# A change to a kernel

A Trainium2 kernel in Tile. Each change is traced through the code before it is run; then its result is given, and at the end why.

## The inputs

From the reference program:

~~~python
D_MODEL = 1024
BATCH = 1
SEQ = 1024
DEPTH = 1
GRID_W = 64
CTX_LEN = 256
MLSTM_HEADS = 4
MLSTM_DH = 128
MLSTM_W = MLSTM_HEADS * MLSTM_DH
MLSTM_CHUNK = 64
QK_CONV = 3
N_GATES = 4 * MLSTM_HEADS
ATTN_HEADS = 8
KV_HEADS = 2
ATTN_DH = 64
ATTN_W = ATTN_HEADS * ATTN_DH
KV_W = KV_HEADS * ATTN_DH
GQA_GROUP = ATTN_HEADS // KV_HEADS
WINDOW = 128
ATTN_BLOCK = 128
ROPE_BASE = 10000.0
ROPE_AXIS_PAIRS = ATTN_DH // 4
MIX_W = MLSTM_W + ATTN_W
IN_SPLITS = (2 * MLSTM_W, 3 * MLSTM_W, 4 * MLSTM_W, 4 * MLSTM_W + N_GATES,
             4 * MLSTM_W + N_GATES + ATTN_W, 4 * MLSTM_W + N_GATES + ATTN_W + KV_W)
IN_COLS = 4 * MLSTM_W + N_GATES + ATTN_W + 2 * KV_W
D_FF = 2816
FFN_CONV = 3
EPS = 1e-6
POOL_WINDOWS = (2, 4, 8, 16)
POOL_GROUP = D_MODEL // 8
POOL_WIDTH = len(POOL_WINDOWS) * POOL_GROUP
DIL_PAIRS = ((128, 1), (512, 4), (2048, 16))
DIL_HEADS_PER_GROUP = 4
DIL_HEADS = len(DIL_PAIRS) * DIL_HEADS_PER_GROUP
DIL_HEAD_DIM = 64
REL_BUCKETS = 32
def setup_inputs(seed=0):
    out = dict(first_inputs(seed))
    for name, value in second_inputs(seed + 1).items():
        if name != "x":
            out[name + "_2"] = value
    return out
def setup_inputs(seed=0):
    import zlib
    import numpy as np
    out = dict(_drawn_inputs(seed))
    spreads = {}
    factors = {'ctx': 2.746,
     'norm_mix': 8.0,
     'norm_ffn': 7.132,
     'qk_conv_b': 64.0,
     'mlstm_norm': 8.0,
     'attn_sink': 8.0,
     'ffn_conv_b': 8.0,
     'attn_norm_g_2': 4.157,
     'pool_scale_2': 6.547,
     's5_a_re_2': 64.0,
     's5_a_im_2': 28.352,
     's5_log_dt_2': 30.144,
     's5_b_re_2': 40.448,
     's5_b_im_2': 39.688,
     's5_c_re_2': 40.776,
     's5_c_im_2': 39.776,
     'ffn_norm_g_2': 13.094,
     'final_norm_g_2': 8.019,
     'rel_bias_2': 3.092}
    for name, (base, spread) in spreads.items():
        noise = np.random.default_rng([zlib.crc32(name.encode()), seed]).standard_normal(out[name].shape)
        drawn = base * np.exp(spread * noise) if base else spread * noise
        out[name] = jnp.asarray(drawn.astype(out[name].dtype))
    for name, factor in factors.items():
        out[name] = (out[name] * factor).astype(out[name].dtype)
    return out
~~~

## The kernel

This version passes the check below. Parts that the changes do not touch are left out, as marked.

~~~python
import math
from contextlib import ExitStack
import numpy as np
import concourse.bass as bass
import concourse.tile as tile
from concourse import mybir
F32 = mybir.dt.float32
F32R = mybir.dt.float32r
BF16 = mybir.dt.bfloat16
AF = mybir.ActivationFunctionType
ALU = mybir.AluOpType
AX = mybir.AxisListType
PSUM = bass.MemoryType.PSUM
DRAM = bass.MemoryType.DRAM
P = 128
D = 1024
T = 1024
KC = D // P
SLOT = 8 * 129
NCTX = 256
# ... lines 21 to 70 left out
    cos = np.zeros((P, T), np.float32)
    sin = np.zeros((P, T), np.float32)
    for p in range(P):
        d = p % 64
        ax, half, i = d // 32, (d % 32) // 16, d % 16
        ang = ((r if ax == 0 else c) * inv[i]).astype(np.float32)
        cos[p] = np.cos(ang)
        sin[p] = np.sin(ang) * (-1.0 if half == 0 else 1.0)
# ... lines 79 to 106 left out
def layout(i):
    A = {}
# ... lines 109 to 116 left out
    W = 512
    o = 0
    qm, km, vm, om = (w_in[:, j * W : (j + 1) * W] for j in range(4))
# ... lines 120 to 122 left out
    qa = w_in[:, o : o + 512]
    o += 512
    ka = w_in[:, o : o + 128]
    va = w_in[:, o + 128 : o + 256]
    A["w_tm"] = np.ascontiguousarray(np.concatenate([vm, va, gates], 1).reshape(KC, P, 656))
    perm = [h for j in range(4) for h in (j, j + 4)]
    qa = qa.reshape(D, 8, 64)[:, perm].reshape(D, 512)
    A["w_fm1"] = fm(np.concatenate([km, qm, om, qa, ka], 1))
    A["gate_b"] = np.ascontiguousarray(i["gate_b"].reshape(1, 16))
    cw = i["qk_conv_w"][0]
# ... lines 133 to 214 left out
class Kern:
    def __init__(self, ctx, tc, A, OUT, dbg):
        self.ctx, self.tc, self.nc, self.A, self.OUT, self.dbg = ctx, tc, tc.nc, A, OUT, dbg
        self.n = 0
# ... lines 219 to 225 stand in the diff
        self.dp = pool("dp", 1, space=DRAM)
    def nm(self, s):
        self.n += 1
        return f"{s}_{self.n}"
    def big(self, name="t", dt=F32):
        return self.slot(name, dt)[:, 0:T]
    def slot(self, name="t", dt=F32):
        return self.s4.tile([P, SLOT], dt, tag="s4", name=self.nm(name))
    def small(self, w, name="c", bufs=None):
        return self.sm.tile([P, w], F32, tag=f"sm{w}", name=self.nm(name), bufs=bufs or 4)
    def pmm(self):
        return self.mm.tile([P, T], F32, tag="mm", name=self.nm("mm"))
    def pax(self, w=512):
        return self.ax.tile([P, w], F32, tag="ax", name=self.nm("ax"))
    def c(self, name):
        o, w = CONST_W[name]
        return self.const[:, o : o + w]
    def smc(self, name, j):
        o, w = SM[name]
        return self.smalls[:, o + j : o + j + 1]
    def setup(self):
        nc, cp, A = self.nc, self.cp, self.A
# ... lines 248 to 254 left out
        self.identb = cp.tile([P, P], BF16, name="identb")
        nc.vector.tensor_copy(self.identb, self.c("ident"))
    def load_w(self, src, kw):
        nc = self.nc
        w = self.wp.tile([P, kw], F32, tag="w", name=self.nm("w"), bufs=3)
        nc.sync.dma_start(w, src)
        hi = self.wp.tile([P, kw], F32R, tag="wh", name=self.nm("wh"))
        lo = self.wp.tile([P, kw], F32R, tag="wl", name=self.nm("wl"))
        nc.scalar.activation(hi, w, AF.Copy)
        nc.vector.tensor_tensor(lo, w, hi.bitcast(F32), ALU.subtract)
        return hi, lo
    def gemm(self, hi, lo, targets, first=True, last=True, k0=0):
        nc = self.nc
        n = len(targets[0][1])
        for k in range(n):
            wh = hi[:, (k0 + k) * P : (k0 + k + 1) * P]
            wl = lo[:, (k0 + k) * P : (k0 + k + 1) * P]
            s = first and k == 0
            e = last and k == n - 1
            for ps, xh, xl in targets:
                nc.tensor.matmul(ps, lhsT=wh, rhs=xh[k], start=s, stop=False)
            for ps, xh, xl in targets:
                nc.tensor.matmul(ps, lhsT=wh, rhs=xl[k], start=False, stop=False)
            for ps, xh, xl in targets:
                nc.tensor.matmul(ps, lhsT=wl, rhs=xh[k], start=False, stop=e)
    def xtargets(self, ps, xh, xl):
        return [
            (ps[:, h * 512 : (h + 1) * 512], [t[:, h * 512 : (h + 1) * 512] for t in xh], [t[:, h * 512 : (h + 1) * 512] for t in xl])
            for h in range(2)
        ]
    def split(self, src, hi, lo, scale=None):
        nc = self.nc
        if scale is None:
            nc.scalar.activation(hi, src, AF.Copy)
            nc.vector.tensor_tensor(lo, src, hi.bitcast(F32), ALU.subtract)
        else:
            nc.scalar.activation(hi, src, AF.Copy, scale=scale)
            nc.vector.scalar_tensor_tensor(lo, src, scale, hi.bitcast(F32), ALU.mult, ALU.subtract)
# ... lines 293 to 301 left out
        for _ in range(3):
# ... lines 303 to 305 left out
    def sumsq(self, acc, x, first, g=None, w=T):
        nc = self.nc
        kw = {} if g is None else {"scale": g}
        if first:
            nc.scalar.activation(acc[:, :w], x, AF.Square, **kw)
        else:
            sq = self.big("sq")
            nc.scalar.activation(sq[:, :w], x, AF.Square, **kw)
            nc.vector.tensor_tensor(acc[:, :w], acc[:, :w], sq[:, :w], ALU.add)
# ... lines 315 to 317 left out
        ps = self.pax(2 * nb)
# ... lines 319 to 337 left out
    def rstd(self, acc, ntok):
        nc = self.nc
        nb = ntok // P
        v, y = self.small(nb, "v"), self.small(nb, "y")
        nc.vector.tensor_scalar(v, self.colsum(acc, ntok), 1.0 / D, EPS, ALU.mult, ALU.add)
        self.rsqrt(y, v, nb)
        return self.bcast(y, ntok)
# ... lines 345 to 356 left out
    def norm_split(self, x, r, g, s, hi, lo, w):
        nc = self.nc
        t = self.big("nt")
        nc.vector.tensor_tensor(t[:, :w], x, r, ALU.mult)
        h = self.big("nh")
        if s is None:
            nc.scalar.activation(h[:, :w], t[:, :w], AF.Copy, scale=g)
        else:
            nc.scalar.activation(h[:, :w], t[:, :w], AF.Identity, scale=g, bias=s)
        nc.scalar.activation(hi, h[:, :w], AF.Copy)
        nc.vector.tensor_tensor(lo, h[:, :w], hi.bitcast(F32), ALU.subtract)
    def dump(self, name, ap):
        if self.dbg and name in self.dbg:
            self.nc.sync.dma_start(self.dbg[name], ap)
    def ada_setup(self):
        nc, A = self.nc, self.A
        self.csil = []
        for n in ("c", "c_ctx"):
            t = self.big(n)
            nc.sync.dma_start(t, A[n].partition_broadcast(P) if A[n].ndim == 1 else A[n][0].partition_broadcast(P))
            s = self.big(n + "s")
            nc.scalar.activation(s, t, AF.Silu)
            self.csil.append(s)
        self.badaT = self.cp.tile([P, 48], F32, name="badaT")
        nc.sync.dma_start(self.badaT, A["b_ada"])
        for a in (8, 32):
# ... lines 383 to 408 stand in the diff
            nc.sync.dma_start(
# ... lines 410 to 445 stand in the diff
        nc.vector.memset(G, 0.0)
        vx, va = [], []
        for b in range(5):
# ... lines 449 to 455 stand in the diff
                w = self.wp.tile([P, nk * cw], F32, tag="w", name=self.nm("wt"), bufs=3)
                nc.sync.dma_start(w.rearrange("p (k c) -> p k c", k=nk), A["w_tm"][k0 : k0 + nk, :, c0 : c0 + cw].rearrange("k p c -> p k c"))
                hi, lo = self.slot("wth", F32R)[:, : nk * cw], self.slot("wtl", F32R)[:, : nk * cw]
                self.split(w, hi, lo)
                wth += [hi[:, j * cw : (j + 1) * cw] for j in range(nk)]
                wtl += [lo[:, j * cw : (j + 1) * cw] for j in range(nk)]
            for b in range(10):
                ps = self.pax()
                pa = ps[:, :cw]
                for k in range(KC):
# ... lines 466 to 476 left out
                v = ep.tile([P, P], F32, tag="va", name=self.nm("va"), bufs=10)
# ... lines 478 to 480 left out
                for d, i in ((0, b), (1, ib)):
                    nc.vector.tensor_tensor(
                        G[:, :, d, i, :],
                        ps[:, 256 + 8 * d : 264 + 8 * d].rearrange("p (g h) -> p g h", g=2),
# ... lines 485 to 570 stand in the diff
            nc.sync.dma_start(t, A["xT"][m * P : (m + 1) * P, :])
            hi, lo = self.load_w(A["w_out"][m], D)
            ps = self.pmm()
            self.gemm(hi, lo, self.xtargets(ps, yh, yl))
            nc.vector.scalar_tensor_tensor(t, ps, self.adaT[:, 16 + m : 17 + m], t, ALU.mult, ALU.add)
            xs.append(t)
# ... lines 577 to 582 stand in the diff
        kx = [self.big("k0x"), self.big("k1x")]
        for v in range(2):
            nc.gpsimd.memset(kx[v], 0.0)
            nc.sync.dma_start(kx[v][64 * v : 64 * v + 64, :], kd[64 * v : 64 * v + 64, :])
        kc = (kc0, kc1)
        q = []
        for j in range(4):
# ... lines 590 to 599 stand in the diff
            W = nk * P
            tq = slice(n * P, (n + 1) * P)
            pv = self.pax()
            for v in range(2):
                mx, den = self.small(4, "mx"), self.small(4, "den")
                ss = []
                for j in range(4):
                    ps = self.pmm()
                    nc.tensor.matmul(ps[:, 0:256], lhsT=q[j][:, tq], rhs=kc[v], start=True, stop=True)
# ... lines 609 to 615 stand in the diff
                        mask = self.const[:, o : o + 768].rearrange("p (a c) -> p a c", a=2)[:, :, 0:256]
                        sw, pw = (t.rearrange("p (a c) -> p a c", a=2) for t in (sw, pw))
                    nc.vector.tensor_tensor_reduce(sw, pw, mask, 1.0, -3e38, ALU.add, ALU.max, mx[:, j : j + 1])
# ... lines 619 to 631 left out
                for k in range(nk):
# ... lines 633 to 635 left out
                    t = self.sm.tile([P, 512], F32, tag="it", name=self.nm("pt"), bufs=2)
                    if k % 2:
                        nc.vector.tensor_copy(t, pt)
                    else:
                        nc.scalar.activation(t, pt, AF.Copy)
# ... lines 641 to 649 stand in the diff
        nc.vector.scalar_tensor_tensor(y[:, 1:w], ps[:, 0 : w - 1], self.smc(wn + "0", j), y[:, 1:w], ALU.mult, ALU.add)
        nc.vector.scalar_tensor_tensor(y[:, 0 : w - 1], ps[:, 1:w], self.smc(wn + "2", j), y[:, 0 : w - 1], ALU.mult, ALU.add)
    def mlstm(self, ep, km, kc, qm, vx, so, G):
        nc = self.nc
        ID, ones = self.c("ident"), self.ones
        t128 = lambda n: ep.tile([P, P], F32, tag="t_" + n, name=self.nm(n))
# ... lines 656 to 658 left out
        e, lf = t128("br"), t128("lf")
# ... lines 660 to 666 left out
        b, cums = t128("b"), t128("cums")
# ... lines 668 to 688 left out
        pm = self.pax(64)
# ... lines 690 to 693 left out
        M = t128("M")
        nc.vector.tensor_tensor_scan(M, br, self.c("wmask")[:, 0:P], m0c, ALU.max, ALU.add)
        Mn = t128("Mn")
# ... lines 697 to 702 left out
        emt, wst, ast, m0b = t128("emt"), t128("wst"), t128("ast"), t128("m0b")
        nc.vector.tensor_tensor(emt, cums, q[:, 0:128], ALU.add)
        nc.scalar.activation(emt, emt, AF.Exp, scale=-1.0)
        nc.vector.tensor_copy(m0b, q[:, 128:256])
        nc.vector.tensor_tensor(wst, b, q[:, 256:384], ALU.subtract)
        nc.scalar.activation(wst, wst, AF.Exp)
# ... lines 709 to 727 stand in the diff
                nc.tensor.transpose(kT[n // 4][:, (n % 4) * P : (n % 4 + 1) * P], src, ID)
# ... lines 729 to 748 left out
            for d in range(2):
                S = self.slot("st").rearrange("p (n e) -> p n e", n=8)
                prev = None
                for i0 in range(0, 9, 3):
                    pp = self.pax()
# ... lines 754 to 757 left out
                    for i in range(i0, i0 + 3):
# ... lines 759 to 763 left out
                        else:
                            dst = S[:, i - 1, :]
# ... lines 766 to 772 left out
            for half in range(2):
# ... lines 774 to 777 left out
                for d in range(2):
                    pd = self.pax()
                    for j in range(4):
                        c = col(d, blk(d, half * 4 + j + 2), h)
                        nc.tensor.matmul(
# ... lines 783 to 787 left out
                            skip_group_check=True,
                        )
                    it = self.sm.tile([P, 512], F32, tag="it", name=self.nm("it"), bufs=2)
                    dt = self.sm.tile([P, 512], F32, tag="dt", name=self.nm("dt"), bufs=2)
# ... lines 792 to 798 stand in the diff
                    sl = slice(half * 512, half * 512 + 512)
                    nc.vector.scalar_tensor_tensor(PT[d][:, sl], ps, sc, dt, ALU.mult, ALU.mult)
                    nc.vector.tensor_tensor(QI[d][:, sl], qm[h][:, sl], it, ALU.mult)
# ... lines 802 to 827 left out
                            nc.vector.scalar_tensor_tensor(t, o, r, t, ALU.mult, ALU.add)
# ... lines 829 to 835 stand in the diff
            nc.vector.tensor_reduce(out=v, in_=sq.rearrange("p (n e) -> p n e", n=8), op=ALU.add, axis=AX.X)
            nc.vector.tensor_scalar(v, v, 1.0 / 128, EPS, ALU.mult, ALU.add)
            y = self.small(8, "hy")
# ... lines 839 to 842 left out
            for half in range(2):
                pt = self.pax()
                for j in range(4):
                    n = half * 4 + j
# ... lines 847 to 857 stand in the diff
            for k in range(KC):
                self.sumsq(acc, xs[k], k == 0)
            r = self.rstd(acc, T)
            hh, hl = [], []
# ... lines 862 to 866 left out
            j0 = 0
            for pn in PIECES1:
                gh, gl = [], []
                for j in range(j0, j0 + pn):
# ... lines 871 to 874 left out
                    pv = self.pmm()
                    self.gemm(hi, lo, self.xtargets(pv, hh, hl))
                    y = tmp("y")
                    c = lambda i: cw[:, i * 22 + j : i * 22 + j + 1]
                    nc.scalar.activation(y, pa, AF.Identity, scale=c(1), bias=c(3))
                    nc.vector.scalar_tensor_tensor(y[:, 1:T], pa[:, 0 : T - 1], c(0), y[:, 1:T], ALU.mult, ALU.add)
# ... lines 881 to 887 stand in the diff
                for m in range(KC):
                    hi, lo = self.load_w(A["w_down"][m, :, j0 * P : (j0 + pn) * P], pn * P)
                    ps = self.pmm()
                    self.gemm(hi, lo, self.xtargets(ps, gh, gl))
# ... lines 892 to 896 left out
    def block2_norm(self, xs):
        nc, A = self.nc, self.A
        acc, accg = self.big("acc"), self.big("accg")
# ... lines 900 to 905 left out
        self.xh, self.xl, self.xd = [], [], []
# ... lines 907 to 922 left out
        per = T // cw
# ... lines 924 to 938 left out
    def spill(self, name, t):
        d = self.dp.tile([P, T], F32, name=self.nm(name), tag=self.nm(name))
        self.nc.sync.dma_start(d, t)
        return d
    def stick(self):
        nc, tc, A = self.nc, self.tc, self.A
        out = []
        with tc.tile_pool(name="sb", bufs=1) as fp:
# ... lines 947 to 980 left out
            for h in range(4):
                q, k = qk[h]
                o = self.big("osb")
                for Q in range(2):
                    po = self.pax()
                    S = half("S")
# ... lines 987 to 1018 left out
    def dilated(self):
        nc, tc, A = self.nc, self.tc, self.A
        ID = self.c("ident")
        out = []
        with tc.tile_pool(name="dl", bufs=1) as fp:
# ... lines 1024 to 1031 left out
            for g, dil in enumerate((1, 4, 8)):
# ... lines 1033 to 1067 left out
                for m in range(4):
# ... lines 1069 to 1071 left out
                    pv = ps.rearrange("p (l s) -> p l s", s=dil)
# ... lines 1073 to 1088 left out
                nt = [self.big("num") for _ in range(2)]
                for n in range(8):
                    prev = n > 0 if g == 0 else (n % 2 == 1 if g == 1 else False)
# ... lines 1092 to 1098 stand in the diff
                        ps = self.pax()
# ... lines 1100 to 1111 left out
                    for c in range(c0, 256, P):
                        pp = self.pax()
# ... lines 1114 to 1121 left out
                    pv = self.pax(256)
# ... lines 1123 to 1188 left out
    def s5(self):
        nc, tc, A = self.nc, self.tc, self.A
        ID = self.c("ident")
        V, G = nc.vector, nc.gpsimd
        out = []
        with tc.tile_pool(name="s5", bufs=1) as fp:
# ... lines 1195 to 1320 left out
            KD = self.dp.tile([32, 16, 240], F32, name=self.nm("KD"), tag="KD")
            zz = self.big("zz")
            G.memset(zz, 0.0)
            for j in range(4):
                nc.sync.dma_start(KD.rearrange("g c k -> (g c) k")[j * 128 : (j + 1) * 128, 0:112], zz[:, 0:112])
            yh, yl = [], []
            for q in range(4):
                gs = slice(8 * q, 8 * q + 8)
                v8 = lambda x: x.rearrange("p (g c) -> p g c", g=8)
                CL = fp.tile([P, 8, 9, 16], F32, tag="CL", name=self.nm("CL"))
                CT = fp.tile([P, 8, 9, 16], F32, tag="CT", name=self.nm("CT"))
                b4 = lambda x: x.unsqueeze(2).to_broadcast([P, 8, 9, 16])
                l4 = lambda x: x[:, gs, :].unsqueeze(3).to_broadcast([P, 8, 9, 16])
# ... lines 1334 to 1404 left out
                S = v8(self.big("S"))
# ... lines 1406 to 1429 left out
                nc.scalar.activation(Yg.rearrange("p k (g c) -> p g k c", g=8), Y, AF.Gelu_apprx_tanh)
                pm = self.pmm()
                for tau in range(8):
                    nc.tensor.transpose(pm[:, tau * P : (tau + 1) * P], Yg[:, tau, :], ID)
                hi, lo = self.big("y5h", F32R), self.big("y5l", F32R)
                nv = lambda x: x.rearrange("p (c k) -> p k c", k=8)
                pv = pm.rearrange("p (k c) -> p k c", k=8)
                nc.scalar.activation(nv(hi), pv, AF.Copy)
                V.tensor_tensor(nv(lo), pv, nv(hi).bitcast(F32), ALU.subtract)
                yh.append(hi)
                yl.append(lo)
            for m in range(4):
                ps = []
                for j in (m, 4 + m):
                    hi, lo = self.load_w(A["w_glu"][j], 512)
                    p = self.pmm()
# ... lines 1446 to 1454 left out
    def pool(self):
        nc, tc, A = self.nc, self.tc, self.A
        out = []
        with tc.tile_pool(name="po", bufs=1) as fp:
            rec = fp.tile([P, 16], F32, name="rec")
            nc.sync.dma_start(rec, A["pool_rec"])
            wp = fp.tile([P, 4, P], F32, name="pw")
            nc.sync.dma_start(wp, A["pool_w"].rearrange("g c d -> c g d"))
            for g in range(4):
                hi, lo = self.load_w(A["w_pool"][g], D)
                ps = self.pmm()
                self.gemm(hi, lo, self.xtargets(ps, self.xh, self.xl))
                u = self.big("u")
                nc.scalar.activation(u, ps, AF.Copy)
                s = u
                for e in range(g + 1):
                    k = 1 << e
                    n = self.big("ws")
                    nc.vector.tensor_tensor(n[:, k:T], s[:, k:T], s[:, 0 : T - k], ALU.add)
                    nc.vector.tensor_copy(n[:, 0:k], s[:, 0:k])
                    s = n
                w = 2 << g
                p = self.big("p")
                nc.vector.tensor_tensor(p[:, 0:w], s[:, 0:w], rec[:, 0:w], ALU.mult)
                nc.vector.tensor_tensor(p[:, 0:w], p[:, 0:w], u[:, 0:w], ALU.subtract)
                nc.vector.scalar_tensor_tensor(p[:, w:T], s[:, w:T], 1.0 / w, u[:, w:T], ALU.mult, ALU.subtract)
                py = self.pmm()
                for c in range(2):
                    nc.tensor.matmul(py[:, c * 512 : (c + 1) * 512], lhsT=wp[:, g, :], rhs=p[:, c * 512 : (c + 1) * 512], start=True, stop=True)
                y = self.big("yp")
                nc.scalar.activation(y, py, AF.Copy, scale=self.smc("pool_scale", g))
                self.dump(f"ypool{g}", y)
                out.append(self.spill("yp", y))
        return out
    def merge(self, ys):
        nc, tc, A = self.nc, self.tc, self.A
        mg = []
        for b in range(4):
            yh, yl = [], []
            for d in ys[b]:
# ... lines 1495 to 1497 left out
                self.split(t, hi, lo, scale=0.5 if b == 3 else None)
                yh.append(hi)
                yl.append(lo)
            for m in range(KC):
                hi, lo = self.load_w(A["w_gate"][b, m], D)
                pg = self.pmm()
                self.gemm(hi, lo, self.xtargets(pg, self.xh, self.xl))
                g = self.big("g")
                nc.scalar.activation(g, pg, AF.Tanh, scale=0.5)
                kw = len(yh) * P
                hi, lo = self.load_w(A[f"w_br{b}"][m], kw)
                pb = self.pmm()
                self.gemm(hi, lo, self.xtargets(pb, yh, yl))
                if b == 0:
                    t = self.big("mg")
                    nc.vector.scalar_tensor_tensor(t, g, 1.0, pb, ALU.add, ALU.mult)
                    mg.append(t)
                else:
                    nc.vector.scalar_tensor_tensor(g, g, 1.0, pb, ALU.add, ALU.mult)
                    nc.gpsimd.tensor_tensor(mg[m], mg[m], g, ALU.add)
        mh, ml = [], []
        for m in range(KC):
            self.dump(f"mg{m}", mg[m])
            hi, lo = self.big("mh", F32R), self.big("ml", F32R)
            self.split(mg[m], hi, lo, scale=0.5)
            mh.append(hi)
            ml.append(lo)
        xs = []
        for m in range(KC):
            t = self.big("x")
            nc.sync.dma_start(t, self.xd[m])
            hi, lo = self.load_w(A["w_out2"][m], D)
            ps = self.pmm()
            self.gemm(hi, lo, self.xtargets(ps, mh, ml))
# ... lines 1532 to 1535 left out
    def block2_ffn(self, xs):
        nc, tc, A = self.nc, self.tc, self.A
        acc = self.big("acc")
# ... lines 1539 to 1541 left out
        hh, hl = [], []
# ... lines 1543 to 1547 left out
        with tc.tile_pool(name="f2", bufs=1) as fp:
            j0 = 0
            for pn in PIECES1:
                gh, gl = [], []
                for j in range(j0, j0 + pn):
                    hi, lo = self.load_w(A["w_up2"][j], D)
                    pa = self.pmm()
                    self.gemm(hi, lo, self.xtargets(pa, hh, hl))
# ... lines 1556 to 1565 stand in the diff
                for m in range(KC):
                    hi, lo = self.load_w(A["w_down2"][m, :, j0 * P : (j0 + pn) * P], pn * P)
                    ps = self.pmm()
                    self.gemm(hi, lo, self.xtargets(ps, gh, gl))
                    nc.vector.tensor_tensor(xs[m], ps, xs[m], ALU.add)
                j0 += pn
        acc = self.big("acc")
# ... lines 1573 to 1578 left out
def build(nc, tc, A, OUT, dbg=None):
    with ExitStack() as ctx:
        K = Kern(ctx, tc, A, OUT, dbg)
        K.setup()
        xs = K.block1_mix()
        K.block1_ffn(xs)
        K.block2_norm(xs)
        ys = {}
        ys[2] = K.stick()
        ys[1] = K.dilated()
        ys[3] = K.s5()
        ys[0] = K.pool()
        xs = K.merge(ys)
        K.block2_ffn(xs)
def kernel(**inputs):
    import concourse.bacc as bacc
    from concourse.bass_utils import run_bass_kernel_spmd
    arrays = layout({n: np.asarray(v) for n, v in inputs.items()})
    nc = bacc.Bacc("TRN2", target_bir_lowering=False, num_devices=1)
    A, maps = {}, {}
    for n, a in arrays.items():
        maps[f"in_{n}_dram"] = a
        A[n] = nc.dram_tensor(f"in_{n}_dram", a.shape, mybir.dt.from_np(a.dtype), kind="ExternalInput").ap()
# ... lines 1602 to 1606 left out
~~~

## The check

Each version is built for the chip and then run in the instruction-level simulator with its race detector on. The run must end, and the outputs must be finite and agree with the reference within bounds. A version can fail by a data race, a semaphore race, a deadlock, NaN or inf, wrong values, a read of memory that it has not written, or a refusal by the build. The simulator fills memory that was never written with NaN and refuses most reads of bytes that still belong to an earlier tile. Tile gives a tile its slot at its first write; tiles of one tag take their slots in the order in which the code first writes them, while other ready work may be reordered; a deadlock over slots is found when the kernel is built.

## Change 1, to the kernel above

~~~diff
--- before.py
+++ after.py
@@ -219,7 +219,7 @@
         pool = lambda name, bufs, **k: ctx.enter_context(tc.tile_pool(name=name, bufs=bufs, **k))
         self.cp = pool("cp", 1)
         self.wp = pool("wp", 2)
-        self.s4 = pool("s4", 34)
+        self.s4 = pool("s4", 31)
         self.sm = pool("sm", 3)
         self.mm = pool("mm", 2, space=PSUM)
         self.ax = pool("ax", 4, space=PSUM)
@@ -383,26 +383,73 @@
             nc.vector.tensor_scalar(self.badaT[:, a : a + 8], self.badaT[:, a : a + 8], 1.0, None, ALU.add)
         self.adaT = self.cp.tile([P, 48], F32, name="adaT")
         self.adaC = self.cp.tile([P, 16], F32, name="adaC")
-    def ada_cols(self, mt, which):
+    def ada_cols(self, mt, ctx=False):
         nc = self.nc
         w = self.wp.tile([P, D], F32, tag="w", name=self.nm("wa"), bufs=3)
         nc.sync.dma_start(w, self.A["w_ada"][mt])
-        for i in which:
-            dst = (self.adaT, self.adaC)[i]
-            junk = self.sm.tile([P, D], BF16, tag="junk", name=self.nm("junk"), bufs=1)
-            nc.vector.tensor_tensor_reduce(
-                junk, w, self.csil[i], 1.0, self.badaT[:, mt : mt + 1], ALU.mult, ALU.add, dst[:, mt : mt + 1]
-            )
+        junk = self.sm.tile([P, D], BF16, tag="junk", name=self.nm("junk"), bufs=1)
+        nc.vector.tensor_tensor_reduce(
+            junk, w, self.csil[0], 1.0, self.badaT[:, mt : mt + 1], ALU.mult, ALU.add, self.adaT[:, mt : mt + 1]
+        )
+        if ctx:
+            t = self.big("wac")
+            nc.gpsimd.tensor_tensor(t, w, self.csil[1], ALU.mult)
+            s = self.small(1, "ac")
+            nc.scalar.activation(t, t, AF.Copy, accum_out=s)
+            nc.vector.tensor_tensor(self.adaC[:, mt : mt + 1], s, self.badaT[:, mt : mt + 1], ALU.add)
     def block1_mix(self):
         nc, tc, A = self.nc, self.tc, self.A
         ex = ExitStack()
         ep = ex.enter_context(tc.tile_pool(name="b1", bufs=1))
-        self.ada_setup()
         xs = []
         for k in range(KC):
             t = self.big("x")
             nc.sync.dma_start(t, A["xT"][k * P : (k + 1) * P, :])
             xs.append(t)
+        self.ada_setup()
+        acc = self.big("acc")
+        for k in range(KC):
+            self.sumsq(acc, xs[k], k == 0)
+        rx = self.rstd(acc, T)
+        gmix = lambda t, k: nc.vector.tensor_tensor(t[:, 8 + k : 9 + k], t[:, 8 + k : 9 + k], self.smc("norm_mix", k), ALU.mult)
+        hh, hl = [], []
+        for k in range(KC):
+            self.ada_cols(k, True)
+            self.ada_cols(8 + k, True)
+            gmix(self.adaT, k)
+            hi, lo = self.big("hh", F32R), self.big("hl", F32R)
+            self.norm_split(xs[k], rx, self.adaT[:, 8 + k : 9 + k], self.adaT[:, k : k + 1], hi, lo, T)
+            hh.append(hi)
+            hl.append(lo)
+        spill = {}
+        cos, sin = self.big("cos"), self.big("sin")
+        def project(m, ch=None, cl=None):
+            hi, lo = self.load_w(A["w_fm1"][m], D)
+            ps = self.pmm()
+            tg = self.xtargets(ps, hh, hl)
+            pc = None
+            if ch:
+                pc = self.pax()[:, :NCTX]
+                tg.append((pc, ch, cl))
+            self.gemm(hi, lo, tg)
+            return ps, pc
+        def rope(ps):
+            s, r = self.big("ro"), self.big("rot")
+            nc.vector.stream_shuffle(r, ps, mask=[(j + 16) % 32 for j in range(32)])
+            nc.vector.tensor_tensor(s, ps, cos, ALU.mult)
+            nc.vector.tensor_tensor(r, r, sin, ALU.mult)
+            nc.vector.tensor_tensor(s, s, r, ALU.add)
+            return s
+        def silu_conv(y, ps, w, j):
+            self.conv3(y, ps, w, "cw", "cb", j)
+            nc.scalar.activation(y, y, AF.Silu)
+        for m in (8, 9, 10, 11):
+            ps, _ = project(m)
+            s = self.big("so")
+            nc.scalar.activation(s, ps, AF.Sigmoid)
+            spill[m] = self.spill("so", s)
+        nc.sync.dma_start(cos, A["rcos"])
+        nc.sync.dma_start(sin, A["rsin"])
         cx = []
         for j in range(2):
             t = self.big("cx")
@@ -410,36 +457,31 @@
                 t.rearrange("p (k t) -> p k t", k=4), A["ctxT"][j * 512 : (j + 1) * 512, :].rearrange("(k p) t -> p k t", p=P)
             )
             cx += [t[:, k * NCTX : (k + 1) * NCTX] for k in range(4)]
-        ax_, ac_ = self.big("ax"), self.big("ac")
+        ac = self.big("ac")
         for k in range(KC):
-            self.sumsq(ax_, xs[k], k == 0)
-        rx = self.rstd(ax_, T)
-        for k in range(KC):
-            self.sumsq(ac_, cx[k], k == 0, w=NCTX)
-        rc = self.rstd(ac_, NCTX)
-        for k in range(KC):
-            self.ada_cols(k, (0, 1))
-            self.ada_cols(8 + k, (0, 1))
-            for t in (self.adaT, self.adaC):
-                nc.vector.tensor_tensor(t[:, 8 + k : 9 + k], t[:, 8 + k : 9 + k], self.smc("norm_mix", k), ALU.mult)
-        self.dump("ada", self.adaT[:, 0:16])
-        hh, hl, ch, cl = [], [], [], []
+            self.sumsq(ac, cx[k], k == 0, w=NCTX)
+        rc = self.rstd(ac, NCTX)
+        ch, cl = [], []
         cht = [self.big("ch", F32R) for _ in range(2)]
         clt = [self.big("cl", F32R) for _ in range(2)]
         for k in range(KC):
-            hi, lo = self.big("hh", F32R), self.big("hl", F32R)
-            self.norm_split(xs[k], rx, self.adaT[:, 8 + k : 9 + k], self.adaT[:, k : k + 1], hi, lo, T)
-            hh.append(hi)
-            hl.append(lo)
+            gmix(self.adaC, k)
             sl = slice((k % 4) * NCTX, (k % 4 + 1) * NCTX)
             hi, lo = cht[k // 4][:, sl], clt[k // 4][:, sl]
             self.norm_split(cx[k], rc, self.adaC[:, 8 + k : 9 + k], self.adaC[:, k : k + 1], hi, lo, NCTX)
             ch.append(hi)
             cl.append(lo)
-        if self.dbg and "hx" in self.dbg:
-            for k in range(KC):
-                nc.sync.dma_start(self.dbg["hx"][k * P : (k + 1) * P], hh[k].bitcast(F32))
-                nc.sync.dma_start(self.dbg["hxl"][k * P : (k + 1) * P], hl[k].bitcast(F32))
+        for m in (12, 13, 14, 15):
+            ps, _ = project(m)
+            spill[m] = self.spill("qa", rope(ps))
+        kc0 = ep.tile([P, NCTX], F32, name="kc0")
+        kc1 = ep.tile([P, NCTX], F32, name="kc1")
+        nc.gpsimd.memset(kc0, 0.0)
+        nc.gpsimd.memset(kc1, 0.0)
+        ps, pc = project(16, ch, cl)
+        nc.scalar.activation(kc0[0:64, :], pc[0:64, :], AF.Copy)
+        nc.scalar.activation(kc1[64:128, :], pc[64:128, :], AF.Copy)
+        spill[16] = self.spill("ka", rope(ps))
         gb = ep.tile([P, 16], F32, name="gb")
         nc.sync.dma_start(gb, A["gate_b"][0].partition_broadcast(P))
         G = ep.tile([P, 2, 2, 16, 4], F32, name="G")
@@ -449,7 +491,7 @@
             t = self.slot("vx").rearrange("p (b h e) -> p b h e", b=2, h=4)
             nc.vector.memset(t[:, :, :, 128:129], 1.0)
             vx += [t[:, 0], t[:, 1]]
-        for c0, cw, per in ((0, 384, 2), (384, 272, 3)):
+        for c0, cw, per in ((384, 272, 3), (0, 384, 2)):
             wth, wtl = [], []
             for k0 in range(0, KC, per):
                 nk = min(per, KC - k0)
@@ -485,86 +527,32 @@
                         gb[:, 8 * d : 8 * d + 8].rearrange("p (g h) -> p g h", g=2),
                         ALU.add,
                     )
-        so, qd = [], []
-        cos, sin = self.big("cos"), self.big("sin")
-        nc.sync.dma_start(cos, A["rcos"])
-        nc.sync.dma_start(sin, A["rsin"])
-        kc0 = ep.tile([P, NCTX], F32, name="kc0")
-        kc1 = ep.tile([P, NCTX], F32, name="kc1")
-        nc.gpsimd.memset(kc0, 0.0)
-        nc.gpsimd.memset(kc1, 0.0)
-        for m in (16, 12, 13, 14, 15, 8, 9, 10, 11):
-            hi, lo = self.load_w(A["w_fm1"][m], D)
-            ps = self.pmm()
-            tg = self.xtargets(ps, hh, hl)
-            if m == 16:
-                pc = self.pax()
-                tg.append((pc[:, :NCTX], ch, cl))
-            self.gemm(hi, lo, tg)
-            s = self.big("so")
-            if m < 12:
-                nc.scalar.activation(s, ps, AF.Sigmoid)
-            else:
-                r = self.big("rot")
-                nc.vector.stream_shuffle(r, ps, mask=[(j + 16) % 32 for j in range(32)])
-                nc.vector.tensor_tensor(s, ps, cos, ALU.mult)
-                nc.vector.tensor_tensor(r, r, sin, ALU.mult)
-                nc.vector.tensor_tensor(s, s, r, ALU.add)
-            sd = self.dp.tile([P, T], F32, name=self.nm("sod"), tag=f"sod{m}")
-            nc.sync.dma_start(sd, s)
-            if m < 12:
-                so.append(sd)
-            elif m < 16:
-                qd.append(sd)
-            else:
-                kd = sd
-                nc.scalar.activation(kc0[0:64, :], pc[0:64, :NCTX], AF.Copy)
-                nc.scalar.activation(kc1[64:128, :], pc[64:128, :NCTX], AF.Copy)
-        for k in range(KC):
-            self.ada_cols(16 + k, (0,))
-            self.ada_cols(24 + k, (0,))
-            self.ada_cols(32 + k, (0,))
-            nc.vector.tensor_tensor(self.adaT[:, 32 + k : 33 + k], self.adaT[:, 32 + k : 33 + k], self.smc("norm_ffn", k), ALU.mult)
-            self.ada_cols(40 + k, (0,))
-        km, kc, qm = [], [], []
-        for m in range(8):
-            hi, lo = self.load_w(A["w_fm1"][m], D)
-            ps = self.pmm()
-            tg = self.xtargets(ps, hh, hl)
-            if m < 4:
-                pc = self.pax()
-                tg.append((pc[:, :NCTX], ch, cl))
-            self.gemm(hi, lo, tg)
-            j = m - 4 if m >= 4 else m + 4
-            y = self.big("qk")
-            self.conv3(y, ps, T, "cw", "cb", j)
-            nc.scalar.activation(y, y, AF.Silu)
-            if m < 4:
-                km.append(y)
-                y = ep.tile([P, NCTX], F32, tag="kc", name=self.nm("kc"), bufs=4)
-                self.conv3(y, pc, NCTX, "cw", "cb", j)
-                nc.scalar.activation(y, y, AF.Silu)
-                kc.append(y)
-            else:
-                qm.append(y)
+        later = list(range(16, 48))
+        km, qm, kc = [], [], []
         for h in range(4):
-            self.dump(f"km{h}", km[h])
-            self.dump(f"qm{h}", qm[h])
-        ym = self.mlstm(ep, km, kc, qm, vx, so, G)
-        for h in range(4):
-            if ym:
-                self.dump(f"ym{h}", ym[h])
+            for m in (h, 4 + h):
+                ps, pc = project(m, *((ch, cl) if m < 4 else ()))
+                y = self.big("qk")
+                j = m - 4 if m >= 4 else m + 4
+                silu_conv(y, ps, T, j)
+                (km if m < 4 else qm).append(self.spill("qk", y))
+                if m < 4:
+                    y = ep.tile([P, NCTX], F32, tag="kc", name=self.nm("kc"), bufs=4)
+                    silu_conv(y, pc, NCTX, j)
+                    kc.append(y)
+                for _ in range(4):
+                    c = later.pop(0)
+                    self.ada_cols(c)
+                    if 32 <= c < 40:
+                        nc.vector.tensor_tensor(self.adaT[:, c : c + 1], self.adaT[:, c : c + 1], self.smc("norm_ffn", c - 32), ALU.mult)
+        mp = ex.enter_context(tc.tile_pool(name="b1m", bufs=1))
+        ym = self.mixers(mp, km, kc, qm, vx, [spill[m] for m in range(8, 12)], G, [spill[m] for m in range(12, 16)], spill[16], kc0, kc1, va)
         yh, yl = [], []
-        for h in range(4):
+        for t in ym:
             hi, lo = self.big("yh", F32R), self.big("yl", F32R)
-            self.split(ym[h], hi, lo)
+            self.split(t, hi, lo)
             yh.append(hi)
             yl.append(lo)
-        ah, al = self.window(ep, qd, kd, kc0, kc1, va)
-        for j in range(4):
-            self.dump(f"ya{j}", ah[j].bitcast(F32))
-        yh += ah
-        yl += al
         xs = []
         for m in range(KC):
             t = self.big("x")
@@ -577,6 +565,21 @@
             self.dump(f"x1{m}", t)
         ex.close()
         return xs
+    def mixers(self, ep, km, kc, qm, vx, so, G, qd, kd, kc0, kc1, va):
+        lstm = self.mlstm(ep, km, kc, qm, vx, so, G)
+        win = self.window(ep, qd, kd, kc0, kc1, va)
+        next(lstm)
+        next(win)
+        ym = []
+        for h in range(4):
+            ym.append(next(lstm))
+            self.dump(f"ym{h}", ym[h])
+            next(win)
+            next(win)
+        ya = next(win)
+        for j in range(4):
+            self.dump(f"ya{j}", ya[j])
+        return ym + ya
     def window(self, ep, qd, kd, kc0, kc1, va):
         nc, A = self.nc, self.A
         ID = self.c("ident")
@@ -590,10 +593,9 @@
             t = self.big("qa")
             nc.sync.dma_start(t, qd[j])
             q.append(t)
-        ah = [self.big("ah", F32R) for _ in range(4)]
-        al = [self.big("al", F32R) for _ in range(4)]
         sink = ep.tile([P, 8], F32, name="sink")
         nc.sync.dma_start(sink, A["sink"][0].partition_broadcast(P))
+        yield
         for n in range(8):
             lo_, hi_ = max(0, n - 1), min(8, n + 2)
             nk = 2 + hi_ - lo_
@@ -609,7 +611,7 @@
                     nc.tensor.matmul(ps[:, 256:512], lhsT=q[j][:, tq], rhs=kx[v][:, lo_ * P : (lo_ + 2) * P], start=True, stop=True)
                     if nk == 5:
                         nc.tensor.matmul(ps[:, 512:640], lhsT=q[j][:, tq], rhs=kx[v][:, (lo_ + 2) * P : hi_ * P], start=True, stop=True)
-                    s = self.slot("ws")[:, 0:640]
+                    s = ep.tile([P, 640], F32, tag="ws", name=self.nm("ws"), bufs=4)
                     sw, pw, mask = s[:, :W], ps[:, :W], self.c("wmask")[:, :W]
                     if n == 0:
                         o = CONST_W["wmask"][0]
@@ -641,9 +643,13 @@
                     vb = va[k] if k < 2 else va[2 + lo_ + k - 2]
                     nc.tensor.matmul(pv[64 * v : 64 * v + 64, :], lhsT=vb[:, 64 * v : 64 * v + 64], rhs=t, start=k == 0, stop=k == nk - 1)
             for j in range(4):
-                nc.scalar.activation(ah[j][:, tq], pv[:, j * P : (j + 1) * P], AF.Copy)
-                nc.vector.tensor_tensor(al[j][:, tq], pv[:, j * P : (j + 1) * P], ah[j][:, tq].bitcast(F32), ALU.subtract)
-        return ah, al
+                nc.scalar.activation(q[j][:, tq], pv[:, j * P : (j + 1) * P], AF.Copy)
+            yield
+        yield q
+    def gtile(self, fp, j):
+        if j < 3:
+            return fp.tile([P, T], F32R, tag="g", name=self.nm("g"), bufs=6)
+        return self.big("g", F32R)
     def conv3(self, y, ps, w, wn, bn, j):
         nc = self.nc
         nc.scalar.activation(y[:, :w], ps[:, :w], AF.Identity, scale=self.smc(wn + "1", j), bias=self.smc(bn, j))
@@ -709,19 +715,21 @@
         nc.vector.tensor_scalar(wst, wst, sc, None, ALU.mult)
         nc.vector.tensor_tensor(ast, m0b, q[:, 256:384], ALU.subtract)
         nc.scalar.activation(ast, ast, AF.Exp)
-        ym = []
         masks = []
         for n in ("mfwd", "mbwd"):
-            mk = ep.tile([P, 512], BF16, tag=n, name=self.nm(n))
-            nc.vector.tensor_copy(mk.rearrange("p (j t) -> p j t", j=4), self.c(n).unsqueeze(1).to_broadcast([P, 4, P]))
+            mk = ep.tile([P, P], BF16, tag=n, name=self.nm(n))
+            nc.vector.tensor_copy(mk, self.c(n))
             masks.append(mk)
-        for n_, t_ in (("b", b), ("lf", lf), ("cums", cums), ("M", M), ("Mn", Mn), ("wst", wst), ("ast", ast), ("m0b", m0b), ("emt", emt)):
-            self.dump("m_" + n_, t_)
-        if self.dbg and "m_stop" in self.dbg:
-            return []
+        yield
         blk = lambda d, i: (i if i < 2 else i) if d == 0 else (1 - i if i < 2 else 11 - i)
         col = lambda d, i, h: d * 64 + i * 4 + h
+        kmd, qmd = km, qm
+        km, qm = [], []
         for h in range(4):
+            for l, d in ((km, kmd), (qm, qmd)):
+                t = self.big("kq")
+                nc.sync.dma_start(t, d[h])
+                l.append(t)
             kT = [self.pax() for _ in range(3)]
             for n in range(10):
                 src = kc[h][:, n * P : (n + 1) * P] if n < 2 else km[h][:, (n - 2) * P : (n - 1) * P]
@@ -792,7 +800,7 @@
                     for j in range(4):
                         c = col(d, blk(d, half * 4 + j + 2), h)
                         nc.scalar.activation(it[:, j * P : (j + 1) * P], pd[:, j * P : (j + 1) * P], AF.Exp, bias=m0b[:, c : c + 1])
-                    nc.tensor.matmul(pd, lhsT=self.identb, rhs=masks[d], start=False, stop=True, skip_group_check=True)
+                    nc.tensor.matmul(pd, lhsT=self.identb, rhs=masks[d].unsqueeze(1).to_broadcast([P, 4, P]), start=False, stop=True, skip_group_check=True)
                     for j in range(4):
                         c = col(d, blk(d, half * 4 + j + 2), h)
                         nc.scalar.activation(dt[:, j * P : (j + 1) * P], pd[:, j * P : (j + 1) * P], AF.Exp, bias=b[:, c : c + 1])
@@ -829,7 +837,6 @@
             self.dump(f"hid{h}", hid)
             sg = self.big("sg")
             nc.sync.dma_start(sg, so[h])
-            ym.append(sg)
             sq = self.big("hsq")
             nc.scalar.activation(sq, hid, AF.Square)
             v = self.small(8, "hv")
@@ -847,11 +854,11 @@
                     nc.tensor.transpose(pt[:, j * P : (j + 1) * P], hid[:, n * P : (n + 1) * P], ID)
                 sl = slice(half * 512, half * 512 + 512)
                 nc.vector.scalar_tensor_tensor(sg[:, sl], pt, self.smc("mlstm_norm", h), sg[:, sl], ALU.mult, ALU.mult)
-        return ym
+            yield sg
     def block1_ffn(self, xs):
         nc, tc, A = self.nc, self.tc, self.A
         with tc.tile_pool(name="f1", bufs=1) as fp:
-            tmp = lambda n: fp.tile([P, T], F32, tag="tmp", name=self.nm(n), bufs=4)
+            tmp = lambda n: fp.tile([P, T], F32, tag="tmp", name=self.nm(n), bufs=2)
             cw = fp.tile([P, 4 * 22], F32, name="fcw")
             nc.sync.dma_start(cw, A["ffn_conv"])
             acc = self.big("acc")
@@ -881,7 +888,7 @@
                     nc.vector.scalar_tensor_tensor(y[:, 0 : T - 1], pa[:, 1:T], c(2), y[:, 0 : T - 1], ALU.mult, ALU.add)
                     nc.scalar.activation(y, y, AF.Gelu_apprx_tanh)
                     nc.vector.tensor_tensor(y, y, pv, ALU.mult)
-                    hi, lo = self.big("gh", F32R), self.big("gl", F32R)
+                    hi, lo = self.gtile(fp, j - j0), self.gtile(fp, j - j0)
                     self.split(y, hi, lo)
                     gh.append(hi)
                     gl.append(lo)
@@ -1092,7 +1099,7 @@
                     k0, c0 = ((n - 1) * P, 0) if prev else (n * P, P)
                     W = 256 - c0
                     sl = slice(n * P, (n + 1) * P)
-                    s4 = self.big("ds").rearrange("p (h c) -> p h c", h=4)
+                    s4 = fp.tile([P, 4, 256], F32, tag="ds", name=self.nm("ds"), bufs=2)
                     m4, d4 = mst[:, g, 0, :, n], mst[:, g, 1, :, n]
                     nm = self.small(4, "nm")
                     for j in range(2):
@@ -1556,10 +1563,10 @@
                     hi, lo = self.load_w(A["w_up2"][22 + j], D)
                     pv = self.pmm()
                     self.gemm(hi, lo, self.xtargets(pv, hh, hl))
-                    y = fp.tile([P, T], F32, tag="tmp", name=self.nm("y"), bufs=4)
+                    y = fp.tile([P, T], F32, tag="tmp", name=self.nm("y"), bufs=2)
                     nc.scalar.activation(y, pa, AF.Silu)
                     nc.vector.tensor_tensor(y, y, pv, ALU.mult)
-                    hi, lo = self.big("gh", F32R), self.big("gl", F32R)
+                    hi, lo = self.gtile(fp, j - j0), self.gtile(fp, j - j0)
                     self.split(y, hi, lo)
                     gh.append(hi)
                     gl.append(lo)
~~~

### Trace

1. The diff, hunk by hunk.
 - Pool `s4` goes from 34 to 31 slots (tag `s4`, `SLOT` = 1032 fp32 = 4128 B).
 - `ada_cols`: the context product moves to GpSimd (`wac`), a ScalarE `accum_out` into `sm1`, then a VectorE add into `adaC`.
 - `block1_mix`: `xs` load first; norm of x, gates 8 to 11 spilled, `cos`/`sin` loaded, then context norm, q and k rope, `kc0`/`kc1`.
 - Weight passes for v and gates swap order to (384,272,3), (0,384,2).
 - `km`/`qm` are spilled to DRAM tiles and 32 `ada_cols` are interleaved; pool `b1m` is opened.
 - `ws` moves to an own tag of 4. `q[j]` takes the attention output.
 - `masks` shrink to [128,128], broadcast as a matmul operand.
 - `gtile`, `tmp` with 2 bufs, and `ds` in pool `dl` with 2 bufs.

2. `ada_cols` with `ctx`: `nc.gpsimd.tensor_tensor(t, w, self.csil[1], ALU.mult)` reads and writes SBUF only, so the rule of the Trainium skill's PSUM page about GpSimd is not touched. `s` is written by `accum_out` before the add reads it, on another engine, an edge that Tile tracks. `badaT` column `mt` is added once. For columns 8 to 15, `badaT` got its 1.0 in `ada_setup`. Closed.

3. Is `adaC` scaled once? `gmix(self.adaC, k)` runs in the context loop, `gmix(self.adaT, k)` in the x loop: once each per k from 0 to 7. The q, k and gate projections read `hh`, `hl` and, for m = 16, `ch`, `cl`, all written earlier. `cos` is written by its DMA before `rope` reads it. Closed by those lines.

4. Does the smaller `s4` hold the norm phase? At the last trip, k = 7: `hh`/`hl` of k 0 to 6 = 14, `xs[7]` 1, `rx` 1, `csil` 2, `nt`, `nh` 2, new hi/lo 2, which makes 22. Earlier trips, k = 0: `xs` 8, `rx` 1, `csil` 2, `wac` 2 at most, `nt`, `nh` 2, hi/lo 2 = 17. Middle trip k = 4: 4 + 8 + 1 + 2 + 2 + 2 + 2 = 21. Fits.

5. The context norm: `hh`/`hl` 16, `csil[0]` 1 (`csil[1]` had its last reader at column 15), `cos`, `sin` 2, `cx` 2, `rc` 1, `cht`/`clt` 4, `nt`, `nh` 2 = 28. Fits 31. The ropes: 16 + 1 + 2 + 4 + 2 for `ro`, `rot` = 25. Fits.

6. The weight passes are the next place. What is alive when they begin?
 - `hh` and `hl`: 16. They are read again by `project(m, ...)` for m = 0 to 7, after the passes.
 - `cht`, `clt`: 4, read again by `project` for m < 4.
 - `csil[0]`: 1, read by `self.ada_cols(c)` for c = 16 to 47, after the passes.
 - `vx`: `for b in range(5)` takes `self.slot("vx")`, first written by `nc.vector.memset(t[:, :, :, 128:129], 1.0)`; 5 slots, read only in `mlstm`.
 Sum: 16 + 4 + 1 + 5 = 26. `cos`, `sin`, `cx`, `rc` have had their last readers.

7. What does one pass take? `hi, lo = self.slot("wth", F32R)[:, : nk * cw], self.slot("wtl", F32R)[:, : nk * cw]` runs once per trip of `for k0 in range(0, KC, per)`. In the first pass `per` = 3, so k0 = 0, 3, 6 with nk = 3, 3, 2: three trips, 6 slots. In the second `per` = 2, so k0 = 0, 2, 4, 6: four trips, 8 slots. All stay alive, since `wth += [...]` feeds `for k in range(KC)` inside `for b in range(10)`. First pass: 26 + 6 = 32. Second: 26 + 8 = 34.

8. The old pool had 34 slots and the old code held the same set at this place: 16 + 4 + 1 + 5 + 8 = 34, exactly the old `bufs`. This agrees with the count of step 7. The new pool has 31. The first pass already wants one more than exists.

9. Could a slot be freed in time by reordering? The 32nd tile is the third `wtl`, k0 = 6, first written in `self.split`.
 - A `wth`/`wtl` slot is freed only after block b = 9 has used it. Every block sums over all eight k, and k = 6 and 7 need the third pair; TensorE runs matmuls in program order as the Trainium skill's page on TensorE states, so b = 0 cannot be passed.
 - An `hh`/`hl` slot is freed only after this pass and after the projections of m 0 to 7. Those write `qk` tiles of the same tag, which come after the blocked tile in write order.
 - `csil[0]` is freed only after the 32 later `ada_cols`. Their `w` tiles share tag `w`, 3 bufs, with the blocked third weight load and follow it in order, and the loads of `project(0)` sit in between.
 - `cht`/`clt` wait for `project` of m = 0 to 3; `vx` waits for `mlstm`.
 Every holder waits on work behind the blocked tile. That is a closed cycle over slots.

10. Could `vx` take its slots later? Its memsets stand before the weight loop in code, and tiles of one tag are first written in code order, so the five come before `wth`. If they were somehow delayed, the pass would start only with them written anyhow.

11. Remaining places, briefly. `masks[d].unsqueeze(1).to_broadcast([P, 4, P])` is a step-0 moving operand in SBUF with 512 columns, one bank; the layout matches the old copy. `q[j][:, tq]` is overwritten after both v trips of block n read it, and later blocks read other columns; closed. `yield sg` gives four tiles, and `window` yields once, then eight times, then `q`: 1 + 8 + 1, matching the `next` calls. `kx` halves are unchanged. In `gtile`, j < 3 gives six pool tiles per piece, 6 bufs; the length of `PIECES1` is left out.

12. Space: `f1` gains 6 × 4096 = 24576 B and loses 2 × 4096 = 8192 B, while `s4` loses 3 × 4128 = 12384 B, a net of 4000 B. The remaining tiles of that scope are not all printed, so no total is formed; it stays a lesser risk.

13. Weighing. The arithmetic of the norms, the generators and the broadcast mask close. The slot demand of 32 and then 34 against 31 does not depend on the schedule and is met in the first weight pass, while the space sum of step 12 is only possible. The forecast is that the build finds a deadlock over `s4` slots.

Verdict before the run: it deadlocks (chance of passing: 4 in 100).

### Result

The version deadlocked.

~~~text
DeadlockException: Deadlock detected!
Tile wtl_250_1120 (needed by I-1122, InstTensorTensor from kernel.py::289) is waiting for a slot of tag 's4' of pool 's4' (bufs=31); all of that tag's slots are held by ch_176_685, ch_177_686, cl_178_687, cl_179_688, cs_10_104, hh_111_356, hh_123_383, hh_39_194, hh_51_221, hh_63_248, hh_75_275, hh_87_302, hh_99_329, hl_100_330, hl_112_357, hl_124_384, hl_40_195, hl_52_222, hl_64_249, hl_76_276, hl_88_303, vx_237_1095, vx_238_1097, vx_239_1099, vx_240_1101, vx_241_1103, wth_243_1107, wth_246_1113, wth_249_1119, wtl_244_1108, wtl_247_1114.
Tile wt_277_1435 (needed by I-1436, InstDMACopy from kernel.py::499) is waiting for a slot of tag 'w' of pool 'wp' (bufs=3); all of that tag's slots are held by wt_248_1117, wt_271_1423, wt_274_1429.
Tile ax_259_1243 (needed by I-1244, InstMatmult from kernel.py::512) is waiting for a slot of tag 'ax' of pool 'ax' (bufs=4); all of that tag's slots are held by ax_251_1123, ax_253_1153, ax_255_1183, ax_257_1213.
If the tiles on a line above must be live at the same time, raise bufs= for their tag or give some of them another tag.
  line 1610, in kernel: with tile.TileContext(nc) as tc:
~~~

## Trying a fix

Steps 6, 7 and 9 found it: the message's 30 holders are 16 `hh`/`hl`, 4 `ch`/`cl`, `cs`, 5 `vx`, 3 `wth`, 2 `wtl`, and `wtl_250` cannot follow. The repair, if `s4` stays at 31, must remove at least three tiles from it in the second pass; `merge` likely has the same shortage.

~~~diff
--- before.py
+++ after.py
@@ -492,4 +492,6 @@
             nc.vector.memset(t[:, :, :, 128:129], 1.0)
             vx += [t[:, 0], t[:, 1]]
+        wx = ExitStack()
+        tp = wx.enter_context(tc.tile_pool(name="b1w", bufs=1))
         for c0, cw, per in ((384, 272, 3), (0, 384, 2)):
             wth, wtl = [], []
@@ -498,5 +500,6 @@
                 w = self.wp.tile([P, nk * cw], F32, tag="w", name=self.nm("wt"), bufs=3)
                 nc.sync.dma_start(w.rearrange("p (k c) -> p k c", k=nk), A["w_tm"][k0 : k0 + nk, :, c0 : c0 + cw].rearrange("k p c -> p k c"))
-                hi, lo = self.slot("wth", F32R)[:, : nk * cw], self.slot("wtl", F32R)[:, : nk * cw]
+                hi = tp.tile([P, nk * cw], F32R, tag="wth", name=self.nm("wth"), bufs=4)
+                lo = self.slot("wtl", F32R)[:, : nk * cw]
                 self.split(w, hi, lo)
                 wth += [hi[:, j * cw : (j + 1) * cw] for j in range(nk)]
@@ -528,4 +531,5 @@
                         ALU.add,
                     )
+        wx.close()
         later = list(range(16, 48))
         km, qm, kc = [], [], []
@@ -1496,4 +1500,6 @@
     def merge(self, ys):
         nc, tc, A = self.nc, self.tc, self.A
+        mx = ExitStack()
+        gp = mx.enter_context(tc.tile_pool(name="mgp", bufs=1))
         mg = []
         for b in range(4):
@@ -1517,5 +1523,5 @@
                 self.gemm(hi, lo, self.xtargets(pb, yh, yl))
                 if b == 0:
-                    t = self.big("mg")
+                    t = gp.tile([P, T], F32, tag=f"mg{m}", name=self.nm("mg")) if m < 4 else self.big("mg")
                     nc.vector.scalar_tensor_tensor(t, g, 1.0, pb, ALU.add, ALU.mult)
                     mg.append(t)
@@ -1530,4 +1536,5 @@
             mh.append(hi)
             ml.append(lo)
+        mx.close()
         xs = []
         for m in range(KC):
~~~

The passes now need 26 + 3 and 26 + 4 slots of 31. `b1w` takes 4 × 3264 = 13056 B and closes before `b1m`, whose printed tiles are larger. In `merge`, `xh`/`xl` 16, `mg` 8, likely `yh`/`yl` 8 and `g` made 33; four `mg` tiles moved leave 29, for 16384 B, less than `f1` holds. The left-out parts of `mlstm`, `stick` and `s5` may still want over 31 slots, and space totals remain unseen; these are the main risks. Chance of passing: 62 in 100.

The patched version deadlocked.

~~~text
DeadlockException: Deadlock detected!
Tile wh_2501_15319 (needed by I-15321, InstActivation from kernel.py::263) is waiting for a slot of tag 'wh' of pool 'wp' (bufs=2); all of that tag's slots are held by wh_2490_15252, wh_2494_15283.
Tile w_2515_15415 (needed by I-15416, InstDMACopy from kernel.py::260) is waiting for a slot of tag 'w' of pool 'wp' (bufs=3); all of that tag's slots are held by w_2500_15317, w_2504_15348, w_2511_15384.
Tile CL_2453_15004 (needed by I-15006, InstTensorTensor from kernel.py::1345) is waiting for a slot of tag 'CL' of pool 's5' (bufs=1); all of that tag's slots are held by CL_2417_14758.
[cut]
~~~

### A second try, on top of the first

The first fault is gone and another that it hid now shows. No line of the cut message names `s4`, but the numbering points there. The `w` tiles stand in pairs with `w_2504` 7 before `w_2511`, as `w_glu` loads do; `CL_2453` lies 36 after `CL_2417`, so it is likely q = 3's, and q = 2 cannot finish with its own `CL`. Held in `s4` are likely `xh`/`xl` 16 and `y5h`/`y5l`, two more per q, up to 8, beside left-out tiles. `glu` needs all eight, so its weights fill `wh`. The line at fault is again 34 to 31. To get back to 34, a repair must supply three slots while q = 2 and 3 run. The pool `s5` is untouched by the change, so the 12384 B that `s4` gave up can hold three early `y5` tiles.

~~~diff
--- before.py
+++ after.py
@@ -1443,5 +1443,6 @@
                 for tau in range(8):
                     nc.tensor.transpose(pm[:, tau * P : (tau + 1) * P], Yg[:, tau, :], ID)
-                hi, lo = self.big("y5h", F32R), self.big("y5l", F32R)
+                y5 = lambda n, own: fp.tile([P, T], F32R, tag=f"{n}{len(yh)}", name=self.nm(n)) if own else self.big(n, F32R)
+                hi, lo = y5("y5h", len(yh) < 2), y5("y5l", len(yh) < 1)
                 nv = lambda x: x.rearrange("p (c k) -> p k c", k=8)
                 pv = pm.rearrange("p (k c) -> p k c", k=8)
~~~

Three tiles of 4096 B, 12288 in all, fit the 12384 B freed in this scope. From q = 2 on, `s4` carries three fewer, so a demand that fitted 34 fits 31; at q = 0 and 1 fewer `y5` tiles exist anyway. `pool` needs little beyond `xh`/`xl`, and `merge` was mended in the first try. What stays open is the space of `f1`, `f2`, `dl` and `b1m`, whose totals rest on left-out lines, and numerics never yet run. Chance of passing: 72 in 100.

The patched version passed the check.

The run confirms that no slot cycle is left and that space and values hold in the simulator; the patched version was not run on a chip. The patch cures the fault but gives up the smaller footprint in three scopes: the 13056 B of `b1w` and the 16384 B of `mgp` are each more than the 12384 B that `s4` gave up, and the 12288 B added to `s5` are nearly all of it. The `merge` hunk was never tested alone, and both it and the `s5` cause guess at left-out lines. In the first try, "30 holders" is false: its own counts sum to 31.

## Why change 1 failed

The rule is in the message of the first run: tiles of one tag that live at the same time need that many `bufs`. Before the change, `pool("s4", 34)` met the demand of 16 + 4 + 1 + 5 + 8 exactly.

The patched kernel then showed a second deadlock, in `s5`, and the same rule decides it. Tiles that stay alive across a loop, such as `y5h` and `y5l`, add to the demand of every later trip, so a tag that is large enough for q = 0 may be too small for a later q. The passing kernel had three more slots there, and the patch supplies three tiles from `fp` in their place. The message is cut before any line on `s4`, so that the missing slots were those of `s4` is inferred; the passing run bears it out, since the second patch moves nothing but those three tiles.

On a chip. The build stops while the instructions are being ordered, so no program exists and nothing reaches a chip.

The trace in hindsight. Steps 6, 7 and 8 decided it and hold. In step 9, "b = 0 cannot be passed" is false: four `ax` tiles are held and `ax_259_1243` waits for a fifth; the cycle stands because every block needs k = 6 and 7. Also in step 9, "the blocked third weight load" is false: `wt_248_1117` holds its slot and `wth_249_1119` its own, and only `wtl` waits. In step 4, "22" at k = 7 leaves out the two `wac` tiles counted at k = 0 and k = 4; it is 24, still below 31. Step 11 did not carry the slot count on to `s5`, where the second deadlock stood. The space doubt of step 12 is answered for the patched version, which was built and passed.

To carry over. When a change lowers `bufs` of a shared tag, count the tiles of that tag alive in every phase that uses it, including operands kept for later phases, and compare the peak with the new number. Do this even for a phase that the change does not touch. If the old number equals the old peak, check that something has left the tag.
